# A change to a kernel

A Trainium2 kernel in raw Bass for eight cores. Each change is traced through the code before it is run; then its result is given, and at the end why.

## The inputs

From the reference program:

~~~python
D_MODEL = 2048
BATCH = 1
SEQ = 8192
DEPTH = 1
CHUNK = 64
SGU_BLOCK = 128
D_A = 2048
G_A = 8
DG_A = D_A // G_A
D_B = 2048
CONV_W = 31
D_FF = 5632
PLE_DIM = 256
IN_COLS = 2 * D_A + 2 * D_B + 2 * D_MODEL
EPS = 1e-6
def setup_inputs(seed: int = 0) -> dict:
    key = jax.random.key(seed)
    ks = iter(jax.random.split(key, 40))
    L = DEPTH
    def w(shape, fan_in):
        return jax.random.normal(next(ks), shape, jnp.float32) * fan_in ** -0.5
    def gain(shape):
        return 1.0 + 0.05 * jax.random.normal(next(ks), shape, jnp.float32)
    def bias(shape):
        return 0.02 * jax.random.normal(next(ks), shape, jnp.float32)
    return {
        "x": jax.random.normal(next(ks), (BATCH, SEQ, D_MODEL), jnp.float32),
        "p": jax.random.normal(next(ks), (DEPTH, BATCH, SEQ, PLE_DIM), jnp.float32),
        "ffn1_norm": gain((L, D_MODEL)),
        "ffn1_w_gate": w((L, D_MODEL, D_FF), D_MODEL),
        "ffn1_w_up": w((L, D_MODEL, D_FF), D_MODEL),
        "ffn1_w_down": w((L, D_FF, D_MODEL), D_FF),
        "mix_norm": gain((L, D_MODEL)),
        "w_in": w((L, D_MODEL, IN_COLS), D_MODEL),
        "sgu_ln_g": gain((L, D_A)),
        "sgu_ln_b": bias((L, D_A)),
        "sgu_w": w((L, G_A, SGU_BLOCK, SGU_BLOCK), SGU_BLOCK) * 0.5,
        "sgu_b": 1.0 + 0.05 * jax.random.normal(next(ks), (L, G_A, SGU_BLOCK), jnp.float32),
        "w_a_proj": w((L, D_A, D_MODEL), D_A),
        "dw_w": w((L, CONV_W, D_B), CONV_W),
        "dw_b": bias((L, D_B)),
        "conv_ln_g": gain((L, D_B)),
        "conv_ln_b": bias((L, D_B)),
        "w_b_proj": w((L, D_B, D_MODEL), D_B),
        "w_out": w((L, D_MODEL, D_MODEL), D_MODEL),
        "ffn2_norm": gain((L, D_MODEL)),
        "ffn2_w_gate": w((L, D_MODEL, D_FF), D_MODEL),
        "ffn2_w_up": w((L, D_MODEL, D_FF), D_MODEL),
        "ffn2_w_down": w((L, D_FF, D_MODEL), D_FF),
        "ple_norm": gain((L, D_MODEL)),
        "w_ple_gate": w((L, D_MODEL, D_MODEL), D_MODEL),
        "w_ple_proj": w((L, PLE_DIM, D_MODEL), PLE_DIM),
        "final_norm": gain((D_MODEL,)),
    }
~~~

## The kernel

This version passes the check below. Parts that the changes do not touch are left out, as marked.

~~~python
import numpy as np
from contextlib import ExitStack
import concourse.bass as bass
import concourse.mybir as mybir
from concourse.bass_utils import run_bass_kernel_spmd
F32 = mybir.dt.float32
BF16 = mybir.dt.bfloat16
ALU = mybir.AluOpType
AF = mybir.ActivationFunctionType
D = 2048
FF = 5632
T = 1024
TN = 512
HN = 32
NDC = 16
# ... lines 16 to 19 left out
NS = 6
V_F1, V_MIX, V_SG, V_SB, V_DWB, V_CG, V_CB, V_F2, V_PLE, V_FIN = range(10)
NV = 10
A, B, H = 0, 1, 2
SLICES = [(0, 16), (16, 32), (32, 44)]
DG0S = (0, 16)
class Marks:
# ... lines 27 to 32 left out
    def ev(self, sem, event, frees=()):
        n = self.count.get(sem, 0) + 1
        self.count[sem] = n
        self.value[sem, event] = n
        for buf in frees:
            self.freed[buf] = (sem, n)
        return 1
    def at(self, sem, event):
        return self.value.get((sem, event), 1)
class Slots:
    def __init__(self, name, n, marks):
        self.name, self.n, self.marks = name, n, marks
        self.where = {}
# ... lines 46 to 50 left out
    def take(self, use):
        i = self.k % self.n
        self.k += 1
        before = self.holder[i]
        self.holder[i] = use
        self.where[use] = i
        self.holder_before[use] = before
        return i, None if before is None else self.marks.freed.get((self.name, before), (None, 1))
class Walked:
    def then_inc(self, sem, n):
        return self
    def wait_ge(self, sem, n):
        return self
# ... lines 64 to 67 left out
def glu_units(i, halo):
    js = list(range(SLICES[i][0] // 2, SLICES[i][1] // 2))
    xs = (A, H, B) if halo else (A, B)
# ... lines 71 to 77 left out
def down_units(i, halo):
    xs = (A, H, B) if halo else (A, B)
    normal = 3 if i == 2 else 8
    for q in range(normal):
        for x in xs:
            yield x, q
    for q in range(normal, 8):
        for x in xs[:-1]:
            yield x, q
    for q in range(normal, 8):
        yield B, q
def wo_units():
    for lo, hi in ((0, 3), (3, 8)):
        for x in (A, B):
            for q in range(lo, hi):
                yield x, q
def ple_units():
    for lo, hi in ((0, 8), (8, 16)):
        for x in (A, B):
            for dc in range(lo, hi):
# ... lines 98 to 113 stand in the diff
    def din(name, shape):
        return nc.dram_tensor(name, shape, F32, kind="ExternalInput").ap()
    xT = din("xT", [D, T])
    xh = din("xh", [D, HN])
# ... lines 118 to 124 left out
    for nm, nt, nk in (("f1g", 22, 16), ("f1u", 22, 16), ("f1d", 16, 16), ("f1e", 8, 12), ("win", 48, 16),
                       ("wa", 8, 16), ("wb", 8, 16), ("wo", 8, 16),
                       ("f2g", 22, 16), ("f2u", 22, 16), ("f2d", 16, 16), ("f2e", 8, 12),
                       ("wpg", 8, 16)):
        wd[nm] = din(nm, [nt, 128, nk * 256])
    wpp_d = din("wpp", [128, 2 * D])
    oT = nc.dram_tensor("oT", [D, T], F32, kind="ExternalOutput").ap()
    hsp = nc.dram_tensor("hsp", [128, 2 * NDC * TN], F32, kind="Internal").ap()
# ... lines 133 to 138 left out
    def sb(name, shape, dt):
        return st.enter_context(nc.sbuf_tensor(name, shape, dt))
    def sem(name):
        return st.enter_context(nc.semaphore(name))
    h = sb("h", [128, 2, NDC, TN], F32)
    xn = sb("xn", [128, 2, NDC, TN], BF16)
    ring = sb("ring", [128, NS, 4096], BF16)
    G = sb("G", [128, 16896], BF16)
    hh = sb("hh", [128, NDC, HN], F32)
    ztail = sb("ztail", [128, NDC, HN], BF16)
    tmp = sb("tmp", [128, 4, TN], F32)
    tmd = sb("tmd", [128, TN], F32)
    tmph = sb("tmph", [128, 4, 2 * HN], F32)
    sq = sb("sq", [128, 4, TN], BF16)
    ident = sb("ident", [128, 128], BF16)
    rs = sb("rs", [128, 2, TN], F32)
    rstdh = sb("rstdh", [128, HN], F32)
# ... lines 156 to 161 stand in the diff
    Cc = sb("Cc", [128, NDC, 128], F32)
    hmask = sb("hmask_sb", [128, 1], F32)
    vstats = sb("vstats", [128, 4, 4, 6], F32)
    vmv = sb("vmv", [128, 4, 2], F32)
    vrs = sb("vrs", [128, 4], F32)
    vnm = sb("vnm", [128, 4], F32)
    ps = st.enter_context(nc.psum_tensor("ps", [128, 8, 512], F32))
# ... lines 169 to 171 left out
    R1 = h[:, A, :, :]
    vtm = h[:, A, :, :].rearrange("p (t a) n -> p t (a n)", t=4)
    hB = h[:, B, :, :].rearrange("p k n -> p (k n)").bitcast(BF16)
    vhat = hB[:, 0:8192].rearrange("p (t c) -> p t c", c=D)
    ya = hB[:, 8192:16384].rearrange("p (k n) -> p k n", n=TN)
    m = [G[:, p * 8192:(p + 1) * 8192].rearrange("p (k n) -> p k n", n=TN) for p in range(2)]
    yb = [m[1], xn[:, A, :, :]]
# ... lines 179 to 185 left out
    ev, at = marks.ev, marks.at
# ... lines 187 to 189 left out
    sqs = Slots("sq", 4, marks)
# ... lines 191 to 196 left out
    w_ld = [sem("w_ld%d" % i) for i in range(NS)]
# ... lines 198 to 200 left out
    consts_ok = sem("consts_ok")
    ident_ok = sem("ident_ok")
    wm_masked = sem("wm_masked")
# ... lines 204 to 209 stand in the diff
    xnh_ok = sem("xnh_ok")
    gate_ok = sem("gate_ok")
# ... lines 212 to 228 left out
    y_ok = sem("y_ok")
# ... lines 230 to 237 left out
    def weight_order():
        def ffn(s):
            for i, (f0, f1) in enumerate(SLICES):
                for j in range(f0 // 2, f1 // 2):
                    yield s + "g", j
                    yield s + "u", j
                for q in range(8):
                    yield (s + "d", i * 8 + q) if i < 2 else (s + "e", q)
        yield from ffn("f1")
        for p in range(2):
            for j in range(8):
                yield "win", 8 + j
            for j in range(8):
                yield "win", 24 + j
                yield "win", 16 + j
            for j in range(8):
                yield "win", j
            for j in range(8):
                yield "win", 32 + j
                yield "wa", j
            for j in range(8):
                yield "win", 40 + j
                yield "wb", j
        for j in range(8):
            yield "wo", j
        yield from ffn("f2")
        for j in range(8):
            yield "wpg", j
    order = list(weight_order())
    def nk_of(t):
# ... lines 268 to 276 stand in the diff
        def bank(use):
            b, freed = banks.take(use)
# ... lines 279 to 281 left out
        def weight(key):
            if key not in have:
                t = tile[0]
                tile[0] += 1
                e.wait_ge(w_ld[t % NS], 16 * (t // NS + 1))
                have[key] = t
            return have[key], wview(have[key])
        def mms(out, lhs, rhs, nk, first=True, ready=None):
            for k in range(nk):
                if ready is not None:
                    e.wait_ge(xn_ok, at(xn_ok, (ready[0], ready[1], k)))
# ... lines 293 to 303 stand in the diff
            i = sqs.where.get((s, H), 0)
            for dc in range(NDC):
# ... lines 306 to 314 stand in the diff
                    tu, wu = weight((s, "u", j))
                    if x == H:
# ... lines 317 to 319 left out
                        for c, (wt, fl) in enumerate(((wg, 0), (wg, 1), (wu, 0), (wu, 1))):
# ... lines 321 to 324 left out
                    for fl in range(2):
                        f = 2 * j + fl
                        for kind, t, wt in (("gate", tg, wg), ("up", tu, wu)):
                            use = (s, kind, x, f)
                            b = bank(use)
# ... lines 330 to 341 stand in the diff
                    if x == H:
                        if q == 0:
                            e.wait_ge(g_ok, at(g_ok, (s, H, f1 // 2 - 1)))
# ... lines 345 to 350 left out
                    if q == 0:
                        e.wait_ge(g_ok, at(g_ok, (s, x, f1 - 1)))
                    for l in range(2):
                        dc = 2 * q + l
                        use = (s, "down", i, x, dc)
# ... lines 356 to 367 stand in the diff
            e.wait_ge(z_ok, at(z_ok, (p, c)))
            for k0 in DG0S:
                j = dgs.where.get((p, c, k0), 0)
                e.wait_ge(dgd_ok, at(dgd_ok, (p, c, k0)))
                e.wait_ge(dga_ok, at(dga_ok, (p, c, k0)))
                for k in range(k0, min(k0 + 16, CW)):
# ... lines 374 to 389 stand in the diff
                t1, _ = weight((p, "v", 2 * cb + 1))
                s0 = t0 % NS
                wt = ring[:, s0:s0 + 2, :].rearrange("p s (k n) -> p s k n", n=256)
                for tb in range(4):
                    use = (p, "v", tb, cb)
                    b = bank(use)
# ... lines 396 to 404 stand in the diff
                ta, wta = weight((p, "glu_a", c // 2))
# ... lines 406 to 409 left out
                if halo:
                    if c == 0:
                        e.wait_ge(xnh_ok, at(xnh_ok, "mix"))
                    b = bank((p, "glu_h", c))
                    for n, wt in enumerate((wtb, wta)):
                        ins = mms(ps[:, b, n * HN:(n + 1) * HN], lambda k: wt[:, k, l * 128:(l + 1) * 128],
                                  lambda k: xnh[:, k, :], NDC, n == 0)
# ... lines 417 to 426 stand in the diff
                b = bank((p, "s", c))
                for tb in range(4):
                    if c == 0:
                        e.wait_ge(vhat_ok, at(vhat_ok, (p, tb)))
                    ins = e.matmul(ps[:, b, tb * 128:(tb + 1) * 128], vhat[:, tb, c * 128:(c + 1) * 128],
                                   wmT[:, c // 2, :], start=(tb == 0), stop=True, skip_group_check=True)
                ins.then_inc(mm_ok, ev(mm_ok, (p, "s", c)))
                b = bank((p, "u", c))
# ... lines 435 to 441 stand in the diff
                    for l in range(2):
# ... lines 443 to 452 left out
                    for l in range(2):
                        use = (p, "mixp", side, 2 * j + l)
                        b = bank(use)
# ... lines 456 to 462 stand in the diff
                    e.wait_ge(m_ok, at(m_ok, (x, 2, NDC - 1)))
                for l in range(2):
                    dc = 2 * q + l
                    use = ("wo", x, dc)
# ... lines 467 to 477 stand in the diff
                use = ("pg", x, dc)
                b = bank(use)
# ... lines 480 to 497 stand in the diff
            for gl in range(4):
# ... lines 499 to 513 stand in the diff
            if freed:
                e.wait_ge(freed[0], freed[1])
            return i
        def sq_take(use):
            i, freed = sqs.take(use)
            if freed:
# ... lines 520 to 525 stand in the diff
            i = sq_take((s, H))
# ... lines 527 to 533 stand in the diff
            e.activation(rstdh[:, :], ps[:, banks.where.get((s, "stath"), 0), 0:HN], AF.Sqrt, bias=EPS).then_inc(
                std_ok, ev(std_ok, (s, H), [("bank", (s, "stath"))]))
        def silu(s, x, f):
            use = (s, "gate", x, f)
            i = tmp_take(use)
            e.wait_ge(mm_ok, at(mm_ok, use))
            e.activation(tmp[:, i, :], ps[:, banks.where[use], :], AF.Silu).then_inc(
                gate_ok, ev(gate_ok, use, [("bank", use)]))
        def ffn(s, nxt):
            halo = s == "f1"
            for i in range(3):
                for n, (x, j) in enumerate(glu_units(i, halo)):
                    if x == H:
                        use = (s, "h", j)
                        k, freed = tmphs.take(use)
                        if freed:
                            e.wait_ge(freed[0], freed[1])
                        e.wait_ge(mm_ok, at(mm_ok, use))
                        e.activation(tmph[:, k, :], ps[:, banks.where[use], 0:2 * HN], AF.Silu).then_inc(
                            gate_ok, ev(gate_ok, use))
                        continue
                    for fl in range(2):
                        silu(s, x, 2 * j + fl)
                        if s == "f1" and i == 0 and n == 0:
                            for dc in range(8 * fl, 8 * fl + 8):
                                if dc % 4 == 0:
                                    e.wait_ge(x_ld[B][dc // 4], 16)
                                square(s, B, dc)
                        if s == "f1" and i == 0 and n == 1 and fl == 0:
                            std(s, B)
            for x, q in down_units(2, halo):
                if x == H:
                    if q == 7:
                        e.wait_ge(hh_ok, at(hh_ok, (s, 2, 7)))
                        square_h(nxt)
                else:
                    for dc in (2 * q, 2 * q + 1):
                        e.wait_ge(h_ok, at(h_ok, (s, 2, x, dc)))
                        square(nxt, x, dc)
                if q == 7 and x == (H if halo else A):
                    std(nxt, A)
                    if halo:
                        std_h(nxt)
            std(nxt, B)
        def diagonals(p, c):
            for k0 in DG0S:
# ... lines 580 to 582 left out
                for k in range(k0 + 1, min(k0 + 16, CW), 2):
                    ins = e.activation(dg[p][:, j, k - k0, :], ident[:, :], AF.Identity, scale=dww[:, c, k:k + 1])
# ... lines 585 to 592 stand in the diff
            use = (p, "glu_b", c)
            i = tmp_take(use)
            e.wait_ge(mm_ok, at(mm_ok, use))
            e.activation(tmp[:, i, :], ps[:, banks.where[use], :], AF.Sigmoid).then_inc(
# ... lines 597 to 600 left out
            if p == 0:
# ... lines 602 to 606 left out
                e.activation(tmph[:, i, 0:HN], ps[:, banks.where[use], 0:HN], AF.Sigmoid).then_inc(
                    gate_ok, ev(gate_ok, use))
                e.wait_ge(z_ok, at(z_ok, (p, c)))
                e.activation(ztail[:, c, :], zt[p][:, zi, TN:TN + HN], AF.Copy).then_inc(ztail_ok, ev(ztail_ok, c))
            else:
                e.wait_ge(ztail_ok, at(ztail_ok, c))
                e.activation(zt[p][:, zi, 0:HN], ztail[:, c, :], AF.Copy).then_inc(zh_ok, ev(zh_ok, (p, c)))
        def mix(p):
            for cb in range(4):
                for tb in range(4):
                    use = (p, "v", tb, cb)
                    if p == 0 and cb == 0:
                        e.wait_ge(h_sp[A][tb], 16)
                    if p == 1 and cb == 0:
                        e.wait_ge(m_ok, at(m_ok, (0, 2, 4 * tb + 3)))
                    e.wait_ge(mm_ok, at(mm_ok, use))
                    e.activation(vtm[:, tb, cb * 512:(cb + 1) * 512], ps[:, banks.where[use], :], AF.Copy).then_inc(
                        v_ok, ev(v_ok, use, [("bank", use)]))
            e.wait_ge(vmv_ok, at(vmv_ok, (p, 3)))
            e.activation(vrs[:, :], vmv[:, :, 1], AF.Sqrt, bias=EPS).then_inc(vsd_ok, ev(vsd_ok, p))
            for c in range(NDC):
                if c >= 1:
                    diagonals(p, c - 1)
                if c >= 2:
                    conv_squares(p, c - 2)
                glu(p, c)
                if c < 4:
                    if c == 0:
                        e.wait_ge(vnm_ok, at(vnm_ok, p))
                    if p == 0 and c % 2 == 0:
                        e.wait_ge(h_sp[B][c // 2], 16)
                    e.activation(vhat[:, c, :], vtm[:, c, :], AF.Identity, bias=vnm[:, c:c + 1],
                                 scale=vrs[:, c:c + 1]).then_inc(vhat_ok, ev(vhat_ok, (p, c)))
# ... lines 640 to 646 stand in the diff
            for c in range(NDC):
                e.wait_ge(yn_ok, at(yn_ok, (p, c)))
                e.activation(yb[p][:, c, :], R1[:, c, :], AF.Silu, bias=vecs[:, V_CB, c:c + 1],
                             scale=vecs[:, V_CG, c:c + 1]).then_inc(yb_ok, ev(yb_ok, (p, c)))
            e.wait_ge(ya_ok, at(ya_ok, (p, NDC - 1)))
            for side in (0, 1):
                for dm in range(NDC):
                    use = (p, "mixg", side, dm)
                    i = tmp_take(use)
                    e.wait_ge(mm_ok, at(mm_ok, use))
                    e.activation(tmp[:, i, :], ps[:, banks.where[use], :], AF.Sigmoid).then_inc(
                        gate_ok, ev(gate_ok, use, [("bank", use)]))
        def wo():
            for x, q in wo_units():
                for dc in (2 * q, 2 * q + 1):
                    e.wait_ge(h_ok, at(h_ok, ("wo", x, dc)))
                    square("f2", x, dc)
                if (x, q) == (A, 7):
                    std("f2", A)
            std("f2", B)
        def ple():
            units = list(ple_units())
            for n, (x, dc) in enumerate(units):
                use = ("pg", x, dc)
                i = tmp_take(use)
                e.wait_ge(mm_ok, at(mm_ok, use))
                e.activation(tmp[:, i, :], ps[:, banks.where[use], :], AF.Sigmoid).then_inc(
                    gate_ok, ev(gate_ok, use, [("bank", use)]))
                if n:
                    xx, dd = units[n - 1]
                    e.wait_ge(h_ok, at(h_ok, ("ple", xx, dd)))
                    square("fin", xx, dd)
                if (x, dc) == (B, 10):
                    std("fin", A)
            e.wait_ge(h_ok, at(h_ok, ("ple", B, NDC - 1)))
            square("fin", B, NDC - 1)
            std("fin", B)
        for dc in range(NDC):
            if dc % 4 == 0:
                e.wait_ge(x_ld[A][dc // 4], 16)
            square("f1", A, dc)
        e.wait_ge(cst, 80)
        square_h("f1")
        std("f1", A)
        std_h("f1")
        ffn("f1", "mix")
        mix(0)
        mix(1)
        wo()
        ffn("f2", "ple")
        ple()
    def dve_prog(e):
        def recip(s, x):
            e.wait_ge(std_ok, at(std_ok, (s, x)))
            e.reciprocal(rs[:, x, :], rs[:, x, :]).then_inc(rstd_ok, ev(rstd_ok, (s, x)))
# ... lines 702 to 714 left out
        def product(s, x, f):
            gate, up = (s, "gate", x, f), (s, "up", x, f)
            e.wait_ge(gate_ok, at(gate_ok, gate))
            e.wait_ge(mm_ok, at(mm_ok, up))
            e.tensor_tensor(gbuf[:, f % 16, x, :], tmp[:, tmps.where[gate], :], ps[:, banks.where[up], :],
                            ALU.mult).then_inc(g_ok, ev(g_ok, (s, x, f), [("bank", up), ("tmp", gate)]))
        def ffn(s, vi, nxt, vn):
            halo = s == "f1"
            for i in range(3):
# ... lines 724 to 752 left out
                for x, q in down_units(i, halo):
                    if x == H:
                        use = (s, "dh", i, q)
                        e.wait_ge(mm_ok, at(mm_ok, use))
                        e.scalar_tensor_tensor(hh[:, 2 * q:2 * q + 2, :],
                                               ps[:, banks.where[use], 0:2 * HN].rearrange("p (k n) -> p k n", n=HN),
                                               0.5, hh[:, 2 * q:2 * q + 2, :], ALU.mult, ALU.add).then_inc(
                            hh_ok, ev(hh_ok, (s, i, q), [("bank", use)]))
                        continue
                    for dc in (2 * q, 2 * q + 1):
                        use = (s, "down", i, x, dc)
                        e.wait_ge(mm_ok, at(mm_ok, use))
                        e.scalar_tensor_tensor(h[:, x, dc, :], ps[:, banks.where[use], :], 0.5, h[:, x, dc, :],
                                               ALU.mult, ALU.add).then_inc(
# ... lines 767 to 786 left out
        def conv_out(p, c):
# ... lines 788 to 791 left out
            e.tensor_scalar(R1[:, c, :], ps[:, banks.where[use], :], vecs[:, V_DWB, c:c + 1], None,
                            ALU.add).then_inc(y_ok, ev(y_ok, (p, c), [("bank", use)]))
        def glu(p, c):
# ... lines 795 to 797 left out
            if p == 0:
# ... lines 799 to 802 left out
                e.scalar_tensor_tensor(zt[p][:, zi, 0:HN], ps[:, banks.where[use], HN:2 * HN], hmask[:, 0:1],
                                       tmph[:, tmphs.where[use], 0:HN], ALU.mult, ALU.mult).then_inc(
# ... lines 805 to 812 left out
        def mix(p):
            n = 0
            for cb in range(4):
                for tb in range(4):
                    e.wait_ge(v_ok, at(v_ok, (p, "v", tb, cb)))
                    e.bn_stats(vstats[:, tb, cb, :], vtm[:, tb, cb * 512:(cb + 1) * 512]).then_inc(
                        vstat_ok, ev(vstat_ok, (p, tb, cb)))
                    if p == 0:
                        if n == 0:
                            recip("mix", B)
                        elif n <= 8:
                            xns("mix", V_MIX, B, 2 * n - 2, 2 * n)
                    n += 1
            for tb in range(4):
                e.wait_ge(vstat_ok, at(vstat_ok, (p, tb, 3)))
                e.bn_aggr(vmv[:, tb, :], vstats[:, tb, :, :].rearrange("p a b -> p (a b)")).then_inc(
                    vmv_ok, ev(vmv_ok, (p, tb)))
# ... lines 830 to 844 left out
            for c in range(NDC):
# ... lines 846 to 851 left out
                e.scalar_tensor_tensor(tmp[:, i, :].rearrange("p (t i) -> p t i", i=128),
                                       ps[:, banks.where[use], :].rearrange("p (t i) -> p t i", i=128),
                                       vecs[:, V_SG, c:c + 1], Cc[:, c:c + 1, :].to_broadcast([128, 4, 128]),
                                       ALU.mult, ALU.add).then_inc(s_ok, ev(s_ok, (p, c), [("bank", use)]))
                for l in range(ln, ln + count):
                    e.tensor_tensor(R1[:, l, :], R1[:, l, :], rs[:, 1, :], ALU.subtract).then_inc(
# ... lines 858 to 864 left out
                e.tensor_tensor(ya[:, c, :], tmp[:, i, :], ps[:, banks.where[use], :], ALU.mult).then_inc(
                    ya_ok, ev(ya_ok, (p, c), [("bank", use)]))
                for l in range(ln, ln + count):
# ... lines 868 to 870 left out
                    e.tensor_tensor(R1[:, l, :], R1[:, l, :], rs[:, 0, :], ALU.mult).then_inc(
                        yn_ok, ev(yn_ok, (p, l)))
                ln += count
                if c == 0:
# ... lines 875 to 881 stand in the diff
                if c == 1:
                    e.wait_ge(std_ok, at(std_ok, (p, "conv")))
                    e.reciprocal(rs[:, 0, :], rs[:, 0, :]).then_inc(rstd_ok, ev(rstd_ok, (p, "conv")))
            for side in (0, 1):
                for dm in range(NDC):
                    gate, use = (p, "mixg", side, dm), (p, "mixp", side, dm)
                    e.wait_ge(gate_ok, at(gate_ok, gate))
                    e.wait_ge(mm_ok, at(mm_ok, use))
                    i = tmps.where[gate]
                    if side == 0:
                        e.tensor_tensor(R1[:, dm, :], tmp[:, i, :], ps[:, banks.where[use], :], ALU.mult).then_inc(
                            m_ok, ev(m_ok, (p, 0, dm), [("bank", use), ("tmp", gate)]))
                    else:
                        e.tensor_tensor(tmp[:, i, :], tmp[:, i, :], ps[:, banks.where[use], :], ALU.mult).then_inc(
                            m_ok, ev(m_ok, (p, 1, dm), [("bank", use)]))
                        e.wait_ge(m_ok, at(m_ok, (p, 1, dm)))
                        e.tensor_tensor(m[p][:, dm, :], tmp[:, i, :], R1[:, dm, :], ALU.add).then_inc(
                            m_ok, ev(m_ok, (p, 2, dm), [("tmp", gate)]))
        def wo():
            for x, q in wo_units():
                for dc in (2 * q, 2 * q + 1):
                    use = ("wo", x, dc)
                    if dc % 4 == 0:
                        e.wait_ge(h_ld[x][dc // 4], 16)
                    e.wait_ge(mm_ok, at(mm_ok, use))
                    e.tensor_tensor(h[:, x, dc, :], h[:, x, dc, :], ps[:, banks.where[use], :], ALU.add).then_inc(
                        h_ok, ev(h_ok, ("wo", x, dc), [("bank", use)]))
                    if x == B and dc >= 6:
                        norm_a("f2", V_F2, dc - 6)
        def final(x, lo, hi):
            e.wait_ge(rstd_ok, at(rstd_ok, ("fin", x)))
            for dc in range(lo, hi):
# ... lines 914 to 916 left out
                e.scalar_tensor_tensor(outs[:, n % 8, :], h[:, x, dc, :], vecs[:, V_FIN, dc:dc + 1], rs[:, x, :],
                                       ALU.mult, ALU.mult).then_inc(o_ok, ev(o_ok, (x, dc)))
        def ple():
            recip("ple", B)
            for n, (x, dc) in enumerate(ple_units()):
                gate, use = ("pg", x, dc), ("pp", x, dc)
                i = tmps.where[gate]
                e.wait_ge(gate_ok, at(gate_ok, gate))
                e.wait_ge(mm_ok, at(mm_ok, use))
                e.tensor_tensor(tmp[:, i, :], tmp[:, i, :], ps[:, banks.where[use], :], ALU.mult).then_inc(
                    pg_ok, ev(pg_ok, (x, dc), [("bank", use)]))
                e.wait_ge(pg_ok, at(pg_ok, (x, dc)))
                e.tensor_tensor(h[:, x, dc, :], h[:, x, dc, :], tmp[:, i, :], ALU.add).then_inc(
                    h_ok, ev(h_ok, ("ple", x, dc), [("tmp", gate)]))
                if n < 6:
                    xns("ple", V_PLE, B, 3 * n, min(3 * n + 3, NDC))
                if n == 26:
                    recip("fin", A)
                if n >= 27:
                    final(A, 0 if n == 27 else 3 * (n - 27) + 1, 3 * (n - 27) + 4)
            recip("fin", B)
            final(B, 0, NDC)
# ... lines 939 to 944 stand in the diff
        for half in range(2):
            use = ("cc", half)
            e.wait_ge(mm_ok, at(mm_ok, use))
            for gl in range(4):
                g = half * 4 + gl
                for c in (2 * g, 2 * g + 1):
                    e.scalar_tensor_tensor(Cc[:, c, :], ps[:, banks.where[use], gl * 128:(gl + 1) * 128],
                                           vecs[:, V_SB, c:c + 1], bsB[:, g, :], ALU.mult, ALU.add).then_inc(
# ... lines 953 to 955 left out
        for q in range(4):
            e.wait_ge(x_ld[A][q], 16)
        recip("f1", A)
        xns("f1", V_F1, A, 0, NDC)
        xn_h("f1", V_F1)
        for q in range(4):
            e.wait_ge(x_ld[B][q], 16)
        ffn("f1", V_F1, "mix", V_MIX)
        mix(0)
        mix(1)
        wo()
        ffn("f2", V_F2, "ple", V_PLE)
        ple()
    def pool_prog(e):
# ... lines 970 to 978 stand in the diff
            if t == f2_start:
                e.wait_ge(s_ok, at(s_ok, (1, NDC - 1)))
                e.dma_start(out=pTb[:, :, :], in_=pTv).then_inc(p_ld, 16)
            if t >= NS:
                done = marks.freed.get(("w", t - NS), (mm_ok, 1))
                e.wait_ge(done[0], done[1])
# ... lines 985 to 990 stand in the diff
        e.dma_start(out=vecs[:, :, :], in_=vecs_d.rearrange("p (v k) -> p v k", k=NDC)).then_inc(cst, 16)
        e.dma_start(out=dww[:, :, :], in_=dww_d.rearrange("p (c k) -> p c k", k=CW)).then_inc(cst, 16)
# ... lines 993 to 997 left out
        for x, q in ((A, 0), (B, 0), (A, 1), (A, 2), (A, 3), (B, 1), (B, 2), (B, 3)):
            e.wait_ge(h_ok, at(h_ok, ("f1", 2, x, 4 * q + 3)))
# ... lines 1000 to 1004 left out
        for q in range(4):
            e.wait_ge(h_sp[A][q], 16)
            e.wait_ge(m_ok, at(m_ok, (1, 2, 4 * q + 3)))
            e.dma_start(out=h[:, A, 4 * q:4 * q + 4, :], in_=hspv[:, A, 4 * q:4 * q + 4, :]).then_inc(h_ld[A][q], 16)
        for x in (A, B):
# ... lines 1010 to 1016 left out
    rings = (banks, tmps, tmphs, sqs, zts, dgs)
# ... lines 1018 to 1089 left out
~~~

## The check

Each version is built for the chip and then run in the instruction-level simulator with its race detector on. The run must end, and the outputs must be finite and agree with the reference within bounds. A version can fail by a data race, a semaphore race, a deadlock, NaN or inf, wrong values, a read of memory that it has not written, or a refusal by the build. The simulator fills memory that was never written with NaN and refuses most reads of bytes that still belong to an earlier tile.

## Change 1, to the kernel above

~~~diff
--- before.py
+++ after.py
@@ -98,16 +98,6 @@
                 yield x, dc
 def chunks_of(units):
     return [(x, 2 * q + l) for x, q in units if x != H for l in range(2)]
-def stat_lag(groups, lag):
-    after = {g: [] for g in groups}
-    rest = []
-    for n, (x, dc) in enumerate(groups):
-        m = n + lag + x
-        if m < len(groups):
-            after[groups[m]].append((x, dc))
-        else:
-            rest.append((x, dc))
-    return after, rest
 XN_A = {2: (0, 3), 3: (3, 6), 4: (6, 9), 5: (9, 12), 6: (12, 14), 7: (14, 16)}
 def build_nc():
     nc = bass.Bass("TRN2", target_bir_lowering=False, dynamic_dma_scratch_size=8192)
@@ -156,6 +146,7 @@
     xnh = sb("xnh", [128, NDC, HN], BF16)
     ones1 = sb("ones1", [128, 128], BF16)
     onesD = sb("onesD", [128, 128], BF16)
+    onesF = sb("onesF", [128, 128], F32)
     vecs = sb("vecs_sb", [128, NV, NDC], F32)
     dww = sb("dww_sb", [128, NDC, CW], F32)
     wmT = sb("wmT", [128, 8, 128], BF16)
@@ -204,6 +195,7 @@
     cc_ok = sem("cc_ok")
     mm_ok = sem("mm_ok")
     sq_ok = sem("sq_ok")
+    sum_ok = sem("sum_ok")
     std_ok = sem("std_ok")
     rstd_ok = sem("rstd_ok")
     xn_ok = sem("xn_ok")
@@ -268,9 +260,6 @@
         return 12 if order[t][0] in ("f1e", "f2e") else 16
     def wview(t):
         return ring[:, t % NS, 0:nk_of(t) * 256].rearrange("p (k n) -> p k n", n=256)
-    f_last = {"f1": stat_lag(chunks_of(down_units(2, True)), 1), "f2": stat_lag(chunks_of(down_units(2, False)), 1)}
-    wo_lag = stat_lag(chunks_of(wo_units()), 1)
-    ple_lag = stat_lag(list(ple_units()), 2)
     def pe_prog(e):
         tile = [0]
         have = {}
@@ -293,11 +282,10 @@
                 ins = e.matmul(out, lhs(k), rhs(k), start=(first and k == 0), stop=(k == nk - 1),
                                skip_group_check=True)
             return ins
-        def stat(s, x, dc):
-            e.wait_ge(sq_ok, at(sq_ok, (s, x, dc)))
-            i = sqs.where.get((s, x, dc), 0)
-            e.matmul(ps[:, 6 + x, :], onesD[:, :], sq[:, i, :], start=(dc == 0), stop=(dc == NDC - 1),
-                     skip_group_check=True).then_inc(mm_ok, ev(mm_ok, (s, "stat", x, dc), [("sq", (s, x, dc))]))
+        def stat(s, x):
+            e.wait_ge(sum_ok, at(sum_ok, (s, x, NDC - 1)))
+            e.matmul(ps[:, 6 + x, :], onesF[:, :], rs[:, x, :], start=True, stop=True,
+                     skip_group_check=True).then_inc(mm_ok, ev(mm_ok, (s, "stat", x)))
         def stat_h(s):
             b = bank((s, "stath"))
             e.wait_ge(sq_ok, at(sq_ok, (s, H)))
@@ -306,9 +294,8 @@
                 ins = e.matmul(ps[:, b, 0:HN], onesD[:, :], sq[:, i, dc * HN:(dc + 1) * HN], start=(dc == 0),
                                stop=(dc == NDC - 1), skip_group_check=True)
             ins.then_inc(mm_ok, ev(mm_ok, (s, "stath"), [("sq", (s, H))]))
-        def ffn(s, nxt, rest):
+        def ffn(s, nxt):
             halo = s == "f1"
-            after, left = f_last[s]
             for i, (f0, f1) in enumerate(SLICES):
                 for n, (x, j) in enumerate(glu_units(i, halo)):
                     tg, wg = weight((s, "g", j))
@@ -330,12 +317,8 @@
                             mms(ps[:, b, :], lambda k: wt[:, k, fl * 128:(fl + 1) * 128], lambda k: xn[:, x, k, :],
                                 NDC, True, (s, x) if f == 0 and kind == "gate" else None).then_inc(
                                 mm_ok, ev(mm_ok, use, [("w", t)]))
-                            if i == 0 and x == A and f == 0 and kind == "gate":
-                                for xx, dc in rest:
-                                    stat(s, xx, dc)
-                            if s == "f1" and i == 0 and x == A and f == 2 and kind == "gate":
-                                for dc in range(NDC):
-                                    stat(s, B, dc)
+                            if i == 0 and x == A and kind == "gate" and f == (2 if s == "f1" else 0):
+                                stat(s, B)
                 for x, q in down_units(i, halo):
                     t, wt = weight((s, "d", i, q))
                     nk = f1 - f0
@@ -356,12 +339,10 @@
                         b = bank(use)
                         mms(ps[:, b, :], lambda k: wt[:, k, l * 128:(l + 1) * 128], lambda k: gbuf[:, k, x, :],
                             nk).then_inc(mm_ok, ev(mm_ok, use, [("w", t)]))
-                        if i == 2:
-                            for xx, dd in after[x, dc]:
-                                stat(nxt, xx, dd)
-                            if halo and (x, dc) == (B, 6):
+                        if i == 2 and (x, dc) == (B, 6):
+                            stat(nxt, A)
+                            if halo:
                                 stat_h(nxt)
-            return left
         def conv(p, c):
             zi = zts.where.get((p, c), 0)
             b = bank((p, "conv", c))
@@ -374,16 +355,14 @@
                     ins = e.matmul(ps[:, b, :], dg[p][:, j, k - k0, :], zt[p][:, zi, 2 + k:2 + k + TN],
                                    start=(k == 0), stop=(k == CW - 1), skip_group_check=True)
                 ins.then_inc(mm_ok, ev(mm_ok, (p, "conv", c, k0), [("dg", (p, c, k0)), ("zt", (p, c))]))
-        def conv_stats(p, c):
-            e.wait_ge(sq_ok, at(sq_ok, (p, "y", c)))
-            e.matmul(ps[:, 6, :], onesD[:, :], sq[:, sqs.where.get((p, "y", c), 0), :], start=(c == 0),
-                     stop=(c == NDC - 1),
-                     skip_group_check=True).then_inc(mm_ok, ev(mm_ok, (p, "csum", c), [("sq", (p, "y", c))]))
-            e.wait_ge(sq_ok, at(sq_ok, (p, "ysq", c)))
-            e.matmul(ps[:, 7, :], onesD[:, :], sq[:, sqs.where.get((p, "ysq", c), 0), :], start=(c == 0),
-                     stop=(c == NDC - 1),
-                     skip_group_check=True).then_inc(mm_ok, ev(mm_ok, (p, "csq", c), [("sq", (p, "ysq", c))]))
-        def mix(p, rest):
+        def conv_stats(p):
+            e.wait_ge(sum_ok, at(sum_ok, (p, "y", NDC - 1)))
+            e.matmul(ps[:, 6, :], onesF[:, :], rs[:, 1, :], start=True, stop=True,
+                     skip_group_check=True).then_inc(mm_ok, ev(mm_ok, (p, "csum")))
+            e.wait_ge(sum_ok, at(sum_ok, (p, "ysq", NDC - 1)))
+            e.matmul(ps[:, 7, :], onesF[:, :], rs[:, 0, :], start=True, stop=True,
+                     skip_group_check=True).then_inc(mm_ok, ev(mm_ok, (p, "csq")))
+        def mix(p):
             halo = p == 0
             for cb in range(4):
                 t0, _ = weight((p, "v", 2 * cb))
@@ -396,9 +375,8 @@
                     mms(ps[:, b, :].rearrange("p (s n) -> p s n", s=2), lambda k: xn[:, p, k, tb * 128:(tb + 1) * 128],
                         lambda k: wt[:, :, k, :], NDC, True, ("mix", p) if cb == 0 and tb == 0 else None).then_inc(
                         mm_ok, ev(mm_ok, use, [("w", t0), ("w", t1)]))
-                    if cb == 0 and tb == 0:
-                        for xx, dc in rest:
-                            stat("mix", xx, dc)
+                    if p == 0 and cb == 0 and tb == 0:
+                        stat("mix", B)
             for c in range(NDC):
                 l = c % 2
                 tb_, wtb = weight((p, "glu_b", c // 2))
@@ -417,10 +395,7 @@
                     ins.then_inc(mm_ok, ev(mm_ok, (p, "glu_h", c), [("w", ta), ("w", tb_)]))
                 if c >= 1:
                     conv(p, c - 1)
-                if c >= 2:
-                    conv_stats(p, c - 2)
             conv(p, NDC - 1)
-            conv_stats(p, NDC - 2)
             for c in range(NDC):
                 l = c % 2
                 t, wt = weight((p, "u", c // 2))
@@ -435,7 +410,7 @@
                 mms(ps[:, b, :], lambda k: wt[:, k, l * 128:(l + 1) * 128], lambda k: xn[:, p, k, :],
                     NDC).then_inc(mm_ok, ev(mm_ok, (p, "u", c), [("w", t)]))
                 if c == 0:
-                    conv_stats(p, NDC - 1)
+                    conv_stats(p)
             for side in (0, 1):
                 for j in range(8):
                     tg, wg = weight((p, "mixg", side, j))
@@ -456,7 +431,6 @@
                         mms(ps[:, b, :], lambda k: wp[:, k, l * 128:(l + 1) * 128], lambda k: src[:, k, :],
                             NDC).then_inc(mm_ok, ev(mm_ok, use, [("w", tp)]))
         def wo():
-            after, left = wo_lag
             for x, q in wo_units():
                 t, wt = weight(("wo", q))
                 if q == 0:
@@ -467,11 +441,9 @@
                     b = bank(use)
                     mms(ps[:, b, :], lambda k: wt[:, k, l * 128:(l + 1) * 128], lambda k: m[x][:, k, :],
                         NDC).then_inc(mm_ok, ev(mm_ok, use, [("w", t)]))
-                    for xx, dd in after[x, dc]:
-                        stat("f2", xx, dd)
-            return left
-        def ple(rest):
-            after, left = ple_lag
+                    if (x, dc) == (B, 6):
+                        stat("f2", A)
+        def ple():
             for n, (x, dc) in enumerate(ple_units()):
                 t, wt = weight(("wpg", dc // 2))
                 l = dc % 2
@@ -480,18 +452,16 @@
                 mms(ps[:, b, :], lambda k: wt[:, k, l * 128:(l + 1) * 128], lambda k: xn[:, x, k, :],
                     NDC, True, ("ple", x) if dc == 0 else None).then_inc(mm_ok, ev(mm_ok, use, [("w", t)]))
                 if n == 0:
-                    for xx, dd in rest:
-                        stat("ple", xx, dd)
+                    stat("ple", B)
                     e.wait_ge(p_ld, 32)
                 use = ("pp", x, dc)
                 b = bank(use)
                 mms(ps[:, b, :], lambda k: wpp[:, k, dc * 128:(dc + 1) * 128],
                     lambda k: pTb[:, k, x * TN:(x + 1) * TN], 2).then_inc(mm_ok, ev(mm_ok, use))
-                for xx, dd in after[x, dc]:
-                    stat("fin", xx, dd)
-            for xx, dd in left:
-                stat("fin", xx, dd)
-        e.wait_ge(consts_ok, 3)
+                if (x, dc) == (B, 9):
+                    stat("fin", A)
+            stat("fin", B)
+        e.wait_ge(consts_ok, 4)
         e.wait_ge(wm_masked, 1)
         for half in range(2):
             b = bank(("cc", half))
@@ -499,15 +469,14 @@
                 ins = e.matmul(ps[:, b, gl * 128:(gl + 1) * 128], ones1[:, :], wmT[:, half * 4 + gl, :],
                                start=(gl == 0), stop=True, skip_group_check=True)
             ins.then_inc(mm_ok, ev(mm_ok, ("cc", half)))
-        for dc in range(NDC):
-            stat("f1", A, dc)
+        stat("f1", A)
         stat_h("f1")
-        left = ffn("f1", "mix", [])
-        mix(0, left)
-        mix(1, [])
-        left = wo()
-        left = ffn("f2", "ple", left)
-        ple(left)
+        ffn("f1", "mix")
+        mix(0)
+        mix(1)
+        wo()
+        ffn("f2", "ple")
+        ple()
     def act_prog(e):
         def tmp_take(use):
             i, freed = tmps.take(use)
@@ -520,6 +489,9 @@
                 e.wait_ge(freed[0], freed[1])
             return i
         def square(s, x, dc):
+            if dc == 0:
+                e.activation(rs[:, x, :], h[:, x, dc, :], AF.Square).then_inc(sq_ok, ev(sq_ok, (s, x, dc)))
+                return
             i = sq_take((s, x, dc))
             e.activation(sq[:, i, :], h[:, x, dc, :], AF.Square).then_inc(sq_ok, ev(sq_ok, (s, x, dc)))
         def square_h(s):
@@ -527,7 +499,7 @@
             e.activation(sq[:, i, :].rearrange("p (k n) -> p k n", n=HN), hh[:, :, :], AF.Square).then_inc(
                 sq_ok, ev(sq_ok, (s, H)))
         def std(s, x):
-            e.wait_ge(mm_ok, at(mm_ok, (s, "stat", x, NDC - 1)))
+            e.wait_ge(mm_ok, at(mm_ok, (s, "stat", x)))
             e.activation(rs[:, x, :], ps[:, 6 + x, :], AF.Sqrt, bias=EPS).then_inc(std_ok, ev(std_ok, (s, x)))
         def std_h(s):
             e.wait_ge(mm_ok, at(mm_ok, (s, "stath")))
@@ -585,8 +557,9 @@
                 ins.then_inc(dga_ok, ev(dga_ok, (p, c, k0)))
         def conv_squares(p, c):
             e.wait_ge(y_ok, at(y_ok, (p, c)))
-            i = sq_take((p, "y", c))
-            e.activation(sq[:, i, :], R1[:, c, :], AF.Copy).then_inc(sq_ok, ev(sq_ok, (p, "y", c)))
+            if c == 0:
+                e.activation(rs[:, 0, :], R1[:, c, :], AF.Square).then_inc(sq_ok, ev(sq_ok, (p, "ysq", c)))
+                return
             i = sq_take((p, "ysq", c))
             e.activation(sq[:, i, :], R1[:, c, :], AF.Square).then_inc(sq_ok, ev(sq_ok, (p, "ysq", c)))
         def glu(p, c):
@@ -640,7 +613,7 @@
             diagonals(p, NDC - 1)
             conv_squares(p, NDC - 2)
             conv_squares(p, NDC - 1)
-            e.wait_ge(mm_ok, at(mm_ok, (p, "csum", NDC - 1)))
+            e.wait_ge(mm_ok, at(mm_ok, (p, "csum")))
             e.activation(rs[:, 1, :], ps[:, 6, :], AF.Copy).then_inc(mu_ok, ev(mu_ok, p))
             e.wait_ge(var_ok, at(var_ok, (p, "var")))
             e.activation(rs[:, 0, :], tmd[:, :], AF.Sqrt, bias=EPS).then_inc(std_ok, ev(std_ok, (p, "conv")))
@@ -875,7 +848,7 @@
                     e.wait_ge(mu_ok, at(mu_ok, p))
                     e.tensor_tensor(tmd[:, :], rs[:, 1, :], rs[:, 1, :], ALU.mult).then_inc(
                         var_ok, ev(var_ok, (p, "musq")))
-                    e.wait_ge(mm_ok, at(mm_ok, (p, "csq", NDC - 1)))
+                    e.wait_ge(mm_ok, at(mm_ok, (p, "csq")))
                     e.wait_ge(var_ok, at(var_ok, (p, "musq")))
                     e.tensor_tensor(tmd[:, :], ps[:, 7, :], tmd[:, :], ALU.subtract).then_inc(
                         var_ok, ev(var_ok, (p, "var")))
@@ -939,6 +912,7 @@
         e.memset(ones1[:, :], 1.0).then_inc(consts_ok, 1)
         e.memset(onesD[:, :], 1.0 / D).then_inc(consts_ok, 1)
         e.memset(ident[:, :], 1.0).then_inc(consts_ok, 1)
+        e.memset(onesF[:, :], 1.0 / D).then_inc(consts_ok, 1)
         e.wait_ge(wm_ld, 16)
         e.memset(wmT[64:128, :, 0:64], 0.0).then_inc(wm_masked, 1)
         e.wait_ge(cst, 80)
@@ -970,9 +944,73 @@
         e.dma_start(out=wmT[:, :, :], in_=wsT_d.rearrange("p (g i) -> p g i", i=128)).then_inc(wm_ld, 16)
         f2_start = order.index(("f2g", 0))
         f2_last = order.index(("f2g", SLICES[2][0] // 2)) + NS
+        def sums(s, x, lo, hi):
+            for dc in range(lo, hi):
+                if dc:
+                    e.wait_ge(sq_ok, at(sq_ok, (s, x, dc)))
+                    if dc == 1:
+                        e.wait_ge(sq_ok, at(sq_ok, (s, x, 0)))
+                    else:
+                        e.wait_ge(sum_ok, at(sum_ok, (s, x, dc - 1)))
+                    e.tensor_tensor(rs[:, x, :], rs[:, x, :], sq[:, sqs.where.get((s, x, dc), 0), :],
+                                    ALU.add).then_inc(sum_ok, ev(sum_ok, (s, x, dc), [("sq", (s, x, dc))]))
+        def conv_sums(p, c):
+            if c == 0:
+                e.wait_ge(y_ok, at(y_ok, (p, 0)))
+                return
+            if c == 1:
+                e.wait_ge(y_ok, at(y_ok, (p, 1)))
+                e.tensor_tensor(rs[:, 1, :], R1[:, 0, :], R1[:, 1, :], ALU.add).then_inc(sum_ok, ev(sum_ok, (p, "y", 1)))
+                e.wait_ge(sq_ok, at(sq_ok, (p, "ysq", 0)))
+            else:
+                e.wait_ge(y_ok, at(y_ok, (p, c)))
+                e.wait_ge(sum_ok, at(sum_ok, (p, "ysq", c - 1)))
+                e.tensor_tensor(rs[:, 1, :], rs[:, 1, :], R1[:, c, :], ALU.add).then_inc(
+                    sum_ok, ev(sum_ok, (p, "y", c)))
+            e.wait_ge(sq_ok, at(sq_ok, (p, "ysq", c)))
+            e.tensor_tensor(rs[:, 0, :], rs[:, 0, :], sq[:, sqs.where.get((p, "ysq", c), 0), :], ALU.add).then_inc(
+                sum_ok, ev(sum_ok, (p, "ysq", c), [("sq", (p, "ysq", c))]))
+        last = {"f1": order.index(("f1e", 0)) + NS, "wo": order.index(("wo", 0)) + NS, "f2": order.index(("f2e", 0)) + NS,
+                "ple": order.index(("wpg", 0)) + NS}
+        glu0 = [i + NS for i, k in enumerate(order) if k == ("win", 24)]
         for t, (name, j) in enumerate(order):
+            for s, nxt in (("f1", "mix"), ("f2", "ple")):
+                q = t - last[s]
+                if 0 <= q < 3:
+                    sums(nxt, B, max(2 * q - 2, 0), 2 * q)
+                    sums(nxt, A, 2 * q, 2 * q + 2)
+                if q == 3:
+                    sums(nxt, B, 4, 6)
+                    sums(nxt, A, 6, NDC)
+                if 4 <= q <= 8:
+                    sums(nxt, B, 2 * q - 2, NDC if q == 8 else 2 * q)
+            q = t - last["wo"]
+            if q == 0:
+                sums("f2", A, 0, 6)
+            if 1 <= q < 3:
+                sums("f2", B, 2 * q - 2, 2 * q)
+            if q == 3:
+                sums("f2", B, 4, 6)
+                sums("f2", A, 6, NDC)
+            if 4 <= q <= 8:
+                sums("f2", B, 2 * q - 2, NDC if q == 8 else 2 * q)
+            for p in range(2):
+                q = t - glu0[p]
+                if q >= 0 and q % 2 == 0 and q < 16:
+                    for c in (q - 3, q - 2):
+                        if c >= 0:
+                            conv_sums(p, c)
+                if q == 16:
+                    for c in (13, 14, 15):
+                        conv_sums(p, c)
+            if t == 6:
+                sums("f1", B, 0, NDC)
+            if t == last["ple"]:
+                sums("fin", A, 0, 8)
+            if t == last["ple"] + 1:
+                sums("fin", B, 0, 2)
             if t == 2:
-                e.wait_ge(consts_ok, 3)
+                e.wait_ge(consts_ok, 4)
                 e.affine_select(ident[:, :], ident[:, :], [[-1, 128]], ALU.is_equal, 0.0, base=0,
                                 channel_multiplier=1).then_inc(ident_ok, 1)
                 e.wait_ge(x_ld[A][3], 16)
@@ -985,6 +1023,11 @@
             if t == f2_last:
                 e.dma_start(out=wpp, in_=wpp_d.rearrange("p (k n) -> p k n", k=2)).then_inc(p_ld, 16)
             e.dma_start(out=ring[:, t % NS, 0:nk_of(t) * 256], in_=wd[name][j]).then_inc(w_ld[t % NS], 16)
+            if t == 1:
+                sums("f1", A, 0, NDC)
+        sums("fin", B, 2, 8)
+        sums("fin", A, 8, NDC)
+        sums("fin", B, 8, NDC)
     def sp_prog(e):
         for q in range(4):
             e.dma_start(out=h[:, A, 4 * q:4 * q + 4, :], in_=xTv[:, 4 * q:4 * q + 4, 0:TN]).then_inc(x_ld[A][q], 16)
~~~

### Trace

1. Hunks, in order.
- `stat_lag` and its three tables go.
- `onesF` [128,128] F32 and semaphore `sum_ok` are added.
- PE `stat(s, x)` becomes one fp32 matmul of `onesF` and `rs[:, x, :]` into bank 6+x.
- The ffn, mix, wo and ple stat calls move; `conv_stats(p)` is one pair at u c=0; `consts_ok` becomes 4.
- ACT: square dc=0 goes straight to `rs[:, x, :]`; `conv_squares` loses its Copy, and its c=0 goes to `rs[:, 0, :]`.
- DVE: waits renamed `csum`/`csq`; a fourth memset.
- Pool: `sums` and `conv_sums` are placed among the weight DMAs.

2. Space. Bytes per partition: h 65536, xn 32768, ring 49152, G 33792, hh 2048, ztail 1024, tmp 8192, tmd 2048, tmph 1024, sq 4096, ident 256, rs 4096, rstdh 128, xnh 1024, ones1 and onesD 512, onesF 512, vecs 640, dww 1984, wmT 2048, Cc 8192, small ones 452. The sum is 219524. The Trainium skill gives 224 KiB active; less the kernel's 8192 of DMA scratch that is 221184. About 1600 bytes remain, before padding of the small tensors. Lines after `ps` are left out, but 512 bytes is the only growth. It fits on what is printed.

3. Operands. Is the fp32 matmul legal? Both operands are F32 in SBUF, N is 512, and the output is one PSUM bank. The Pool adds read F32 `rs`, BF16 `sq` or F32 `R1`, all SBUF, so the rule that GpSimd cannot touch PSUM is kept. `onesF` is written by the DVE's fourth memset; PE waits `consts_ok` 4 before any stat, and Pool's ident wait also became 4.

4. Chain in `sums`. For dc=1 Pool waits `sq_ok` for dc 1 and for dc 0, then adds `sq` into `rs`. For dc=2 it waits for dc 2 and `sum_ok` of dc 1, and so to dc 15. The Pool-to-Pool wait is explicit. `sum_ok` is incremented by Pool alone and `sq_ok` by ACT alone, so the counts are unambiguous. Each add frees its sq slot; dc 0 takes none. H still takes a slot, and `stat_h` frees it.

5. `conv_sums`. c=1 writes `rs[:,1]` from R1 0 and 1, waits ysq 0 (and y 1), then ysq 1, and adds. c=2 waits y_ok 2 and sum_ok ysq 1, whose count exceeds y 1, so both accumulators are ordered. At c=15, y 15 is implied by the whole chain. Can DVE's in-place subtract of R1 overtake Pool's reads? It follows `mu_ok`, which follows `csum`, which waits `(p, "y", 15)`. Closed.

6. Is `rs` still live when ACT writes Square dc=0 or Pool starts y?
- mix A/B: the square follows `h_ok` (f1,2,x,0), a DVE event after the f1 normalisations that read rs.
- conv p=0: ACT's write follows y_ok(0,0), and Pool's follows y_ok(0,1); DVE's `xns("mix", V_MIX, B, ...)` finishes while n <= 8 in the v loop, before any conv_out.
- conv p=1: y_ok(1,0) follows p=0's subtracts and multiplies on the DVE.
- f2: `h_ok("wo", ...)` follows p=1's yn.
- fin B: square B0 waits h_ok("ple",B,0), n=8, while xns B ends at n=5.
The DVE queue is strict FIFO as the Trainium skill states it, and each wait is on a later DVE completion. Closed.

7. rs after the sums. `std` writes rs only after `mm_ok` of the stat that read it. The conv Copy to `rs[:,1]` waits `csum`. The Sqrt into `rs[:,0]` waits `var_ok`, whose DVE instruction waited `csq`. No overwrite precedes PE's read.

8. Banks 6 and 7. Can a new stat meet an old reader? Bank 6: ACT's std mix A precedes the conv squares on ACT; csum waits sum y 15, itself after ysq 14, hence after sq_ok. Bank 7: DVE's read of csq precedes y_ok of p=1 and later h_ok("wo"); std mix B precedes the conv squares. Closed.

9. Deadlock is the main suspicion: Pool now blocks before weight DMAs. At start, t=1 issues tile 1 and sums f1 A. ACT needs only x loads and slots freed by this Pool loop. f1 B at t=6: tiles 0 to 5 are issued, PE can run f=0, 1 and gate f=2, so ACT's silus release squares B 0..15. PE then waits in `stat(s, B)` after f=2's gate, at the old place; the order of `glu_units` is partly unprinted, but that place is unchanged.

10. Last ffn slice. With i0 the index of f1e 0, t=i0+6+q has tiles through i0+5+q issued. Pool order is A0-1; B0-1, A2-3; B2-3, A4-5; B4-5, A6-15; then B6-15 in pairs. `down_units` gives ACT the same order: three A/B rounds, then A q3-7, then B q3-7. At q=3 tiles through i0+8 cover f1e 7. PE's `stat(nxt, A)` follows B dc 6, whose weight f1e 3 is resident, and A15's square precedes it. At q=8, B14-15 needs only f1e 7. The next `stat("mix", B)` needs v tiles i0+8 and i0+9, already issued. f2 is the same without H.

11. wo: q=0 sums A0-5 with wo 0..2 resident; B0-5 follow by q=3, then A6-15 with wo through 8, then B. ACT's order from (0,3),(3,8) matches. `stat("f2", A)` sits after B6, the same place the old lag of 1 put A15.

12. Conv, i24 the index of win 24, t=i24+6+q. At q=2: c=0. At q=4: c=1,2. At q=14: c=11,12. At q=16: 13,14,15. For c=q-2, ACT squares it in iteration q, needing glu tiles through i24+q-1; i24+q+5 are issued. ACT's fifth slot (c=5, iteration 7) needs sum 1 at q=4, which requires only tile i24+3 released by glu c=3. At q=16, tile win 0 is resident, so PE reaches u c=0 and waits in `conv_stats` for sums Pool is computing. No cycle.

13. ple: f2e 0 + 14 equals wpg 6, which is also last["ple"]. Pool first closes ple B14-15, then fin A0-7 with wpg 0..5 resident; PE's `stat("ple", B)` at n=0 is thus served. Then B0-1 before wpg 7, B2-7, A8-15, B8-15, matching `ple_units`. `stat("fin", A)` comes after B9; ACT squares A15 in unit B8; std A follows gate B10, and the DVE's recip is at n=26, which is B10. Closed.

14. Values. onesF is 1/D, the sums cover all 16 chunks (dc 0 as seed), and mean and mean square are formed as before with fp32 accumulation. The conv mean now uses fp32 y, and its zero chunk squares in fp32. No scale changes.

15. Weighing. No fault was found. The riskiest new access is Pool's `tensor_tensor` into `rs[:, 1, :]` at conv c=1, closed by `e.wait_ge(y_ok, at(y_ok, (p, 1)))`; the riskiest waits are the sums before weight DMAs, closed by the tile counts of steps 10 to 13. Remaining doubt lies in left-out lines and the tight space. The forecast is that it passes.

Verdict before the run: it passes the check (chance of passing: 85 in 100).

### Result

The version passed the check. It also gave the right result on a Trainium2 chip.

## Why change 1 passed

A near version deadlocked:

~~~text
DeadlockException: Deadlock detected!
simulate(): machine quiescent with 5 timeline(s) still parked — deadlock:
  Core 0: PL waits for ACT, ACT waits for PL.
  Core 0: PL is stuck at I-24789 (EventSemaphore, just before kernel.py:955): sq_ok (Sem146) is 47 and must be >= 48. ACT I-19555 (Activation, kernel.py:496) would add 1, but comes 1 instruction after I-19554, where ACT is stuck; 146 more instructions would add to it.
  Core 0: ACT is stuck at I-19554 (EventSemaphore, just before kernel.py:496): sum_ok (Sem147) is 40 and must be >= 49. PL I-24791 (TensorTensor, kernel.py:955) would add 1, but comes 2 instructions after I-24789, where PL is stuck; 169 more instructions would add to it.
[cut]
~~~

From that version to this one:

~~~diff
--- before.py
+++ after.py
@@ -978,9 +978,9 @@
                 q = t - last[s]
                 if 0 <= q < 3:
+                    sums(nxt, B, max(2 * q - 2, 0), 2 * q)
                     sums(nxt, A, 2 * q, 2 * q + 2)
-                    sums(nxt, B, max(2 * q - 2, 0), 2 * q)
                 if q == 3:
+                    sums(nxt, B, 4, 6)
                     sums(nxt, A, 6, NDC)
-                    sums(nxt, B, 4, 6)
                 if 4 <= q <= 8:
                     sums(nxt, B, 2 * q - 2, NDC if q == 8 else 2 * q)
~~~

The riskiest place is the Pool loop over `for s, nxt in (("f1", "mix"), ("f2", "ple"))`: Pool frees ACT's squares, but `sq` has four slots shared by A and B, and both sides work through in fixed queue order. ACT squares in `down_units` order: A and B alternate up to q=2, so B4, B5 come before A6, A7, A8. Chunk 0 takes no slot. Counted in takes, A8 needs the slot that B4 holds.

This version puts `sums(nxt, B, 4, 6)` ahead of `sums(nxt, A, 6, NDC)`, so B4 is added and freed before Pool waits for A8.

The near version had them the other way round. Its `sq_ok` after f1 is 33 (A 16, H 1, B 16), so A7 is the 47th count and A8 the 48th: Pool stood at "is 47 and must be >= 48". `sum_ok` after f1 is 30; A7's add makes 40, and A8 to A15 would take it to 48, so B4's add is count 49: ACT stood at "is 40 and must be >= 49". Each waited for the other. The rule comes from the code's slot counts and the message: a consumer that frees slots must take them in an order that the producer can reach with four slots.

The q<3 swap was not run alone; in hand count the near order there does not block.

The trace in hindsight. The forecast was right. Step 10 decided it: "Pool order is" `B4-5, A6-15`, and "ACT the same order", which is what the near version broke. Two details are false and change nothing in the forecast: step 1 gives the renamed `csum` wait to the DVE, but in the diff it stands before ACT's Copy into `rs[:, 1, :]`, and only the `csq` wait is the DVE's; step 11 says "wo through 8", but there are only wo 0 to 7, and the ninth tile issued by then is f2g 0. Step 10 compared orders but did not count the four `sq` slots, so it did not show how tight the order is; the near run supplies that. Step 9 leaned on `glu_units`, partly unprinted, and step 2 on left-out lines after `ps`; its sum of 219524 recounts correctly, leaving 1660 bytes. The pass settles both doubts for this build and for the simulator; the chip result is reported separately as right.

To carry over. When another engine becomes the one that frees slots of a small shared ring, write out the producer's order and the consumer's order as one list with slot numbers, and check at each wait that the slot's previous holder is freed earlier in the consumer's own queue.
